# A change to a kernel

A Trainium2 kernel in raw Bass. Each change is traced through the code before it is run; then its result is given, and at the end why.

## The inputs

From the reference program:

~~~python
D_MODEL = 1024
BATCH = 1
SEQ = 1024
DEPTH = 2
GRID_W = 64
D_MIX = 1024
EPS = 1e-6
POOL_WIDTH = 256
POOL_WINDOWS = (2, 4, 8, 16)
POOL_GROUPS = 4
POOL_GDIM = POOL_WIDTH // POOL_GROUPS
ATTN_HEADS = 8
ATTN_KV_HEADS = 2
HEAD_DIM = 64
ATTN_GROUP = ATTN_HEADS // ATTN_KV_HEADS
ATTN_WIDTH = ATTN_HEADS * HEAD_DIM
KV_WIDTH = ATTN_KV_HEADS * HEAD_DIM
Q_BLOCK = 128
ROPE_THETA = 10000.0
GDN_HEADS = 4
GDN_DK = 64
GDN_DV = 64
GDN_QK_WIDTH = GDN_HEADS * GDN_DK
GDN_WIDTH = GDN_HEADS * GDN_DV
GDN_CONV = 5
GDN_CHUNK = 64
N_DIR = 2
D_FF = 2816
FFN_CONV = 3
IN_SIZES = (POOL_WIDTH, ATTN_WIDTH, KV_WIDTH, KV_WIDTH, GDN_QK_WIDTH, GDN_QK_WIDTH, GDN_WIDTH, GDN_WIDTH, N_DIR * GDN_HEADS, N_DIR * GDN_HEADS)
D_IN = sum(IN_SIZES)
kernel_name = "hybrid_pool_gqa_gdn_encoder"
_drawn_inputs = setup_inputs
def setup_inputs(seed: int = 0) -> dict:
    key = jax.random.key(seed)
    ks = jax.random.split(key, 20)
    f32 = jnp.float32
    nrm = lambda k, shape, scale: jax.random.normal(k, shape, f32) * scale
    x = jax.random.normal(ks[0], (BATCH, SEQ, D_MODEL), f32)
    pre_mix_norm = 1.0 + nrm(ks[1], (DEPTH, D_MODEL), 0.02)
    post_mix_norm = 1.0 + nrm(ks[2], (DEPTH, D_MODEL), 0.02)
    pre_ffn_norm = 1.0 + nrm(ks[3], (DEPTH, D_MODEL), 0.02)
    post_ffn_norm = 1.0 + nrm(ks[4], (DEPTH, D_MODEL), 0.02)
    w_in = nrm(ks[5], (DEPTH, D_MODEL, D_IN), D_MODEL ** -0.5)
    pool_w = nrm(ks[6], (DEPTH, POOL_GROUPS, POOL_GDIM, POOL_GDIM), POOL_GDIM ** -0.5)
    pool_scale = 1.0 + nrm(ks[7], (DEPTH, POOL_WIDTH), 0.1)
    q_norm = 1.0 + nrm(ks[8], (DEPTH, HEAD_DIM), 0.02)
    k_norm = 1.0 + nrm(ks[9], (DEPTH, HEAD_DIM), 0.02)
    gdn_conv = nrm(ks[10], (DEPTH, GDN_CONV, 2 * GDN_QK_WIDTH + GDN_WIDTH), GDN_CONV ** -0.5)
    gdn_a_log = jnp.log(jax.random.uniform(ks[11], (DEPTH, N_DIR, GDN_HEADS), f32, 1.0, 16.0))
    dt = jnp.exp(jax.random.uniform(ks[12], (DEPTH, N_DIR, GDN_HEADS), f32, jnp.log(0.001), jnp.log(0.1)))
    gdn_dt_bias = dt + jnp.log(-jnp.expm1(-dt))
    gdn_norm = 1.0 + nrm(ks[13], (DEPTH, GDN_DV), 0.02)
    w_out = nrm(ks[14], (DEPTH, D_MIX, D_MODEL), D_MIX ** -0.5)
    w_up = nrm(ks[15], (DEPTH, D_MODEL, 2 * D_FF), D_MODEL ** -0.5)
    ffn_conv = nrm(ks[16], (DEPTH, FFN_CONV, 2 * D_FF), FFN_CONV ** -0.5)
    w_down = nrm(ks[17], (DEPTH, D_FF, D_MODEL), D_FF ** -0.5)
    return {"x": x, "pre_mix_norm": pre_mix_norm, "post_mix_norm": post_mix_norm, "pre_ffn_norm": pre_ffn_norm, "post_ffn_norm": post_ffn_norm, "w_in": w_in, "pool_w": pool_w, "pool_scale": pool_scale, "q_norm": q_norm, "k_norm": k_norm, "gdn_conv": gdn_conv, "gdn_a_log": gdn_a_log, "gdn_dt_bias": gdn_dt_bias, "gdn_norm": gdn_norm, "w_out": w_out, "w_up": w_up, "ffn_conv": ffn_conv, "w_down": w_down}
def setup_inputs(seed=0):
    import zlib
    import numpy as np
    out = dict(_drawn_inputs(seed))
    spreads = {}
    factors = {'post_ffn_norm': 3.478, 'q_norm': 8.0, 'k_norm': 8.0, 'gdn_norm': 4.722}
    for name, (base, spread) in spreads.items():
        noise = np.random.default_rng([zlib.crc32(name.encode()), seed]).standard_normal(out[name].shape)
        drawn = base * np.exp(spread * noise) if base else spread * noise
        out[name] = __import__('jax').numpy.asarray(drawn.astype(out[name].dtype))
    for name, factor in factors.items():
        out[name] = (out[name] * factor).astype(out[name].dtype)
    return out
~~~

## The kernel

This version passes the check below. Parts that the changes do not touch are left out, as marked.

~~~python
from contextlib import ExitStack
import numpy as np
import concourse.bass as bass
from concourse import mybir
F32 = mybir.dt.float32
F32R = mybir.dt.float32r
ACT = mybir.ActivationFunctionType
ALU = mybir.AluOpType
AX = mybir.AxisListType
P = 128
DEPTH, T, D = 2, 1024, 1024
KT = D // P
HALF = T // 2
EPS = 1e-6
HD = 64
NQT = 4
NCH = 16
CH = 64
NDP = 4
FT = 22
PARTS = FT // 2
POOL_T, Q_T, K_T, V_T, GK_T, GQ_T, GV_T, Z_T = 0, 2, 6, 7, 8, 10, 12, 14
# ... lines 23 to 25 left out
MIX_T = 8
# ... lines 27 to 30 left out
RING = 3
# ... lines 32 to 36 left out
def _plan():
    uses, jobs, at = [0] * 4, [0] * 4, {}
    def add(name, pair, job, times=1):
        at[name] = (pair, uses[pair], jobs[pair])
# ... lines 41 to 46 left out
    def job(name):
        add(name, 2 + flip[0], True)
        flip[0] ^= 1
    for u in range(6, N_IN):
        add(("in", u), u % 2, False)
        for name in MIX_JOBS.get(u, []):
            job(name)
# ... lines 54 to 60 stand in the diff
        job(("gn", pr))
    for u in range(N_OUT):
        add(("out", u), u % 2, False)
# ... lines 64 to 71 left out
MIX_JOBS = {
    8: [("hn", 0)],
    9: [("hn", 1), ("hn", 2), "gp"],
    10: [("hn", 3), ("bc", 0), ("bc", 1)],
    11: [("hn", 4), ("bc", 2), ("bc", 3)],
    12: [("rope", 4), ("gram", 0), ("gram", 1)],
# ... lines 78 to 88 stand in the diff
    with ExitStack() as ctx:
        KB = 1024
        base = 1152
        R1, R2, R3, RW = base, base + 64 * KB, base + 128 * KB, base + 160 * KB
        RC = RW + 36 * KB
        cursor = [RC]
        def at(name, shape, dt, off):
            return nc.alloc_sbuf_tensor_at(name, shape, dt, offset=off)
        def small(name, shape, dt=F32):
            n = int(np.prod(shape[1:])) * 4
            off = cursor[0]
# ... lines 100 to 111 stand in the diff
        decayed = at("decayed", [P, NDP, CH], F32, R2 + 4 * KB * K_T + 2 * KB)
        v_new = at("v_new", [P, 2, NDP, CH], F32, R2 + 4 * KB * V_T)
        h = at("h", [P, KT, T], F32, R3)
        att = at("att", [P, NDP * NCH, CH], F32, R3)
        ng = at("ng", [P, NDP * NCH, CH], F32, R3 + 16 * KB)
        sys_ = at("sys", [P, CH, CH], F32, R3 + 16 * KB)
        tt = at("tt", [P, NDP * NCH, CH], F32, R3 + 16 * KB)
        of = at("of", [P, NDP, NCH, CH], F32, R3 + 16 * KB)
# ... lines 120 to 123 left out
        nsq, nacc, nrs, nxf = proj[:, 0:2, :], proj[:, 2, :], proj[:, 3, :], proj[:, 4:6, :]
# ... lines 125 to 136 left out
        ident, bones, perm = (cst[:, i * P:(i + 1) * P] for i in range(3))
        ones = cst[:, 3 * P:4 * P]
        selbc = cst[:, 4 * P:8 * P].rearrange("p (d m) -> p d m", d=NDP)
# ... lines 140 to 145 left out
        gb = small("gb", [P, T])
        gp = small("gp", [P, 8, NCH])
        glt = small("glt", [P, NCH, NDP])
        skb = small("skb", [P, NDP, NCH])
        skg = small("skg", [P, NDP, NCH])
        beta_i = small("beta_i", [P, CH])
        beta_n = small("beta_n", [P, CH])
        sneg = small("sneg", [P, 1])
# ... lines 154 to 165 stand in the diff
        assert cursor[0] <= 229368, cursor[0]
        ps = nc.alloc_psum_tensor("ps", [P, 8, HALF], F32)
        def sem(name):
            return ctx.enter_context(nc.semaphore(name))
# ... lines 170 to 176 left out
        unit_done = [sem(f"unit_done{s}") for s in range(RING)]
        pair_free = [sem(f"pair_free{q}") for q in range(4)]
# ... lines 179 to 184 stand in the diff
        sq_added = sem("sq_added")
        rs_ready = sem("rs_ready")
        xf_ready = sem("xf_ready")
# ... lines 188 to 214 left out
        t_back = sem("t_back")
# ... lines 216 to 227 left out
        y_ready = sem("y_ready")
        rinv_ready = sem("rinv_ready")
# ... lines 230 to 237 stand in the diff
        su_ready = sem("su_ready")
        st_ready = sem("st_ready")
        ot_ready = sem("ot_ready")
# ... lines 241 to 253 left out
        def pair_before(layer, name, extra=0):
            q, n, _ = USE[name]
            return pair_free[q], layer * PAIR_USES[q] + n + extra
        def job_at(layer, name, extra=0):
            q, _, n = USE[name]
            return job_done[q], layer * PAIR_JOBS[q] + n + extra + 1
        def pair_after(layer, name):
            return pair_before(layer, name, 1)
        def banks(name):
            q = USE[name][0]
            return ps[:, 2 * q:2 * q + 2, :].rearrange("p a t -> p (a t)")
        def bank(q, half):
# ... lines 266 to 271 stand in the diff
            return vec[:, bass.ds(V_FCONV + 3 * which * FT + 3 * f + tap, 1)]
        def down_jobs(layer, q, parts):
            return layer * PAIR_JOBS[q] + USE[("down", q - 2)][2] + 4 * parts
        def inst(dp, t):
            return dp * NCH + (t if dp < 2 else NCH - 1 - t)
        block = ctx.enter_context(nc.Block())
        @block.sync
        def _(sp):
# ... lines 280 to 289 left out
                sp.dma_start(stg[:, s, :], weights[bass.ds(row, 1)].rearrange("a p n -> (a p) n"))\
                  .then_inc(w_loaded[s], 16)
# ... lines 292 to 300 stand in the diff
                sp.dma_start(proj[:, 0:2, :], tables).then_inc(tab_in, 16)
                with sp.Fori(0, 4) as it:
# ... lines 303 to 307 left out
                for d in range(2):
                    sp.dma_start(b_dram[d], gb[32 * d:32 * d + 4, :]).then_inc(b_out, 16)
                sp.wait_ge(b_out, 32 * (layer + 1))
                sp.dma_start(beta_i[:], b_dram.rearrange("d r (c f) -> (d r c) f", f=CH)).then_inc(b_back, 16)
                for pr in range(2):
                    sp.wait_ge(*pair_after(layer, ("gram", pr)))
# ... lines 314 to 323 left out
                for d in range(2):
                    for e in range(2):
                        sp.dma_start(tt[64 * e:64 * e + 64, 32 * d:32 * d + 32, :],
                                     t_dram[d * 64 + e * 32:d * 64 + e * 32 + 32].rearrange("i p f -> p i f"))\
                          .then_inc(t_back, 16)
                sp.wait_ge(y_ready, 8 * (layer + 1))
# ... lines 330 to 332 left out
                sp.wait_ge(h_out, 32 * layer + 16)
# ... lines 334 to 340 stand in the diff
                    for j in range(RING):
                        load(layer, 1, 14 + j, it, RING)
                sp.wait_ge(h_out, 32 * layer + 32)
# ... lines 344 to 350 stand in the diff
        def _(pool):
# ... lines 352 to 356 left out
            def x_lo_tiles(layer, n, src):
                for k in range(1, KT, 2):
# ... lines 359 to 364 stand in the diff
                x_lo_tiles(layer, 0, lambda k: nxf[:, k % 2, :])
# ... lines 366 to 373 left out
                for j in range(1, CH - 1):
# ... lines 375 to 377 left out
                    for a in range(j + 1, CH, rows):
# ... lines 379 to 382 left out
                        if j == CH - 2:
                            pool.wait_ge(*pair_after(layer, ("in", 15)))
# ... lines 385 to 396 left out
                for gi in range(2):
# ... lines 398 to 413 left out
                    for r, S in ((slice(0, 64), B), (slice(64, P), A)):
# ... lines 415 to 420 left out
                        pool.tensor_tensor(S, S, edge[r, gi, 0:1].to_broadcast([64, T]), ALU.mult)
                        pool.drain()
# ... lines 423 to 428 stand in the diff
                for dp in range(NDP):
                    pool.tensor_tensor(kg[:, dp * NCH:(dp + 1) * NCH, :],
                                       proj[:, GK_T + dp % 2, :].rearrange("p (c f) -> p c f", f=CH),
# ... lines 432 to 434 left out
                    split_lo(layer, 1, u)
# ... lines 436 to 446 stand in the diff
                s, n = unit(stream, u, it, stride)
# ... lines 448 to 453 left out
            def square(layer, norm, k, src):
                act.wait_ge(sq_added, 32 * layer + 8 * norm + (k - 1 if norm or k >= 2 else 0))
                sq = late_work if norm == 3 else proj
# ... lines 457 to 463 stand in the diff
                act.wait_ge(s, v)
                act.activation(row, banks(name), ACT.Ln, scale=1.0 / D, bias=eps1[:, 0:1])\
                    .then_inc(pair_free[USE[name][0]], 1)
                act.drain()
                act.activation(row, row, ACT.Exp, scale=-0.5).then_inc(rs_ready, 1)
            def x_hi_norm(layer, sub):
                for k in range(KT):
                    act.wait_ge(xf_ready, 16 * layer + 8 * sub + k + 1)
# ... lines 472 to 474 left out
            with act.Fori(0, DEPTH) as layer:
# ... lines 476 to 590 left out
                vt = banks("vt").rearrange("p (a e f) -> p a e f", a=8, e=2)
                act.activation(va[:, :, 0, 0:HD], vt[:, :, 0, :], ACT.Copy)
# ... lines 593 to 598 stand in the diff
                    act.activation(prob[:, kt % 2, :], bank_pair(1 + kt % 2), ACT.Exp, scale=HD ** -0.5)\
                       .then_inc(prob_ready, 1)
                def first_of_next(n):
                    act.wait_ge(score_ready, 8 * n + 9)
                    act.wait_ge(pv_done, 8 * n + 7)
                    act.activation(prob[:, 0, :], bank_pair(1), ACT.Exp, scale=HD ** -0.5).then_inc(prob_ready, 1)
                def head(i, e, ahead):
# ... lines 606 to 619 left out
                    act.activation(rinv[r, :], rinv[r, :], ACT.Exp, scale=-1.0).then_inc(rinv_ready, 1)
# ... lines 621 to 627 left out
                for g in range(2):
                    s, v = job_at(layer, ("pool", g))
                    act.wait_ge(s, v)
                    act.activation(proj[:, POOL_T + g, :], banks(("pool", g)), ACT.Copy,
# ... lines 632 to 641 stand in the diff
                       .then_inc(pair_free[USE[("u", dp)][0]], 1)
# ... lines 643 to 645 left out
                for t in range(NCH):
# ... lines 647 to 661 stand in the diff
                    act.wait_ge(s, v)
                    r = of[:, 2 + g, :, :].rearrange("p c f -> p (c f)")
                    act.activation(r, banks(("gn", g)), ACT.Ln, scale=1.0 / HD, bias=eps1[:, 0:1])\
                       .then_inc(pair_free[USE[("gn", g)][0]], 1)
                    act.drain()
                    act.activation(r, r, ACT.Exp, scale=-0.5).then_inc(ors, 1)
                act.wait_ge(y_ready, 8 * (layer + 1))
# ... lines 669 to 672 left out
                for u in range(N_OUT):
# ... lines 674 to 678 left out
                    act.wait_ge(sq_added, 32 * layer + 8 + u - 1)
                    act.activation(nsq[:, u % 2, :], banks(("out", u)), ACT.Square).then_inc(sq_ready, 1)
# ... lines 681 to 716 left out
        def _(dve):
# ... lines 718 to 722 left out
            def wait_job(layer, name):
                dve.wait_ge(*job_at(layer, name))
            def norm_col(norm, k):
                return vec[:, V_NORM + 8 * norm + k:V_NORM + 8 * norm + k + 1]
            def add_squares(layer, norm, work):
                sq, acc = work[:, 0:2, :], work[:, 2, :]
                dve.wait_ge(sq_ready, 32 * layer + 8 * norm + 2)
                dve.tensor_tensor(acc, sq[:, 0, :], sq[:, 1, :], ALU.add).then_inc(sq_added, 2)
                for k in range(2, KT):
                    dve.drain()
                    dve.wait_ge(sq_ready, 32 * layer + 8 * norm + k + 1)
                    dve.tensor_tensor(acc, acc, sq[:, k % 2, :], ALU.add).then_inc(sq_added, 1)
# ... lines 735 to 738 left out
            def norm_x(layer, sub):
                dve.wait_ge(rs_ready, 4 * layer + 2 * sub + 1)
                for k in range(KT):
                    if k >= 2:
                        x_hi_before = 24 * layer + 16 * sub + k - 1
                        if k % 2 == 0:
                            x_lo_tile(layer, 2 * sub, k - 2, nxf[:, 0, :])
                            dve.drain()
# ... lines 747 to 752 stand in the diff
            def combine(layer, sub, rs):
                dve.wait_ge(rs_ready, 4 * layer + 2 * sub + 2)
                dve.wait_ge(h_back, 16 * (2 * layer + sub + 1))
# ... lines 756 to 773 stand in the diff
                    for j in range(RING):
# ... lines 775 to 778 left out
                        for n, tap in enumerate((0, 1, 3, 4)):
# ... lines 780 to 782 left out
                            ins = dve.scalar_tensor_tensor(tile[:, a:b], acc[:, a + tap - 2:b + tap - 2], w,
                                                           tile[:, a:b], ALU.mult, ALU.add)
                        ins.then_inc(pair_free[j], 1)
# ... lines 786 to 788 left out
                dve.tensor_scalar(u_, e_, 1.0, None, ALU.add).then_inc(gate_u, 1)
# ... lines 790 to 823 left out
                    tile, swapped = proj[:, HN_TILES[j], :], banks(("rope", j))
# ... lines 825 to 829 left out
                    dve.tensor_tensor(tile, tile, swapped, ALU.add).then_inc(free(("rope", j)), 1)
                def by_chunk(ap):
                    return ap.rearrange("p (c f) -> p c f", f=CH)
# ... lines 833 to 868 left out
                for pr in range(2):
                    dve.drain()
                    wait_job(layer, ("gram", pr))
                    for dp in (pr, 2 + pr):
                        i = slice(dp * NCH, (dp + 1) * NCH)
                        ins = dve.tensor_tensor(ng[:, i, :], by_chunk(banks(("gram", pr))), (ng if dp < 2 else att)[:, i, :], ALU.mult)
# ... lines 875 to 878 left out
                for pr in range(2):
                    wait_job(layer, ("kq", pr))
                    for dp in (pr, 2 + pr):
                        i = slice(dp * NCH, (dp + 1) * NCH)
                        ins = dve.tensor_tensor(att[:, i, :], by_chunk(banks(("kq", pr))), att[:, i, :], ALU.mult)
                    ins.then_inc(free(("kq", pr)), 1)
# ... lines 885 to 892 left out
                def q_lo_split(i, e, n):
                    r = slice(64 * e, 64 * e + 64)
# ... lines 895 to 905 stand in the diff
                                      mask8[0:8].unsqueeze(2).to_broadcast([8, 8, P]), ALU.mult).then_inc(mrow_ready, 1)
# ... lines 907 to 917 left out
                dve.tensor_copy(kb[64:72].rearrange("p e (a b) -> p (e a) b", b=P), ones[64:72, :].unsqueeze(1).to_broadcast([8, 16, P]))\
                   .then_inc(kv_ready, 1)
# ... lines 920 to 931 stand in the diff
                    dve.tensor_tensor(proj[r, bass.ds(Q_T + i, 1), :].rearrange("p a t -> p (a t)"),
# ... lines 933 to 958 stand in the diff
                dve.wait_ge(*pair_after(layer, ("u", NDP - 2)))
                dve.wait_ge(sc_exp, layer + 1)
                dve.memset(state[:, 0], 0.0).then_inc(st_ready, 1)
                for t in range(NCH):
# ... lines 963 to 966 left out
                    dve.tensor_tensor(v_new[:, t % 2], u_all[:, t], by_dp(0), ALU.subtract).then_inc(vnew_ready, 1)
                    if t < NCH - 1:
                        dve.wait_ge(su_ready, (NCH - 1) * layer + t + 1)
                        dve.tensor_tensor(state[:, (t + 1) % 2], decayed[:], by_dp(1), ALU.add).then_inc(st_ready, 1)
                dve.wait_ge(ot_out, NCH * (layer + 1))
                for gi in range(2):
                    dve.tensor_tensor(of[:, gi], of[:, gi], of[:, 2 + gi], ALU.add).then_inc(osum, 1)
                for k in (0, 2, 4):
                    x_lo_tile(layer, 1, k, proj[:, Y_TILES[k], :])
                for gi in range(2):
                    dve.wait_ge(ors, 2 * layer + gi + 1)
                    o = of[:, gi].rearrange("p c f -> p (c f)")
                    dve.scalar_tensor_tensor(o, o, vec[:, V_GN:V_GN + 1], of[:, 2 + gi].rearrange("p c f -> p (c f)"), ALU.mult, ALU.mult)
                    dve.drain()
                    dve.tensor_tensor(proj[:, Z_T + gi, :], proj[:, Z_T + gi, :], o, ALU.mult).then_inc(ygdn, 1)
# ... lines 982 to 988 stand in the diff
                def conv3(which, f, buf):
# ... lines 990 to 992 left out
                    dve.scalar_tensor_tensor(buf[:, 0:T - 1], acc[:, 1:T], ffn_tap(f, which, 2), buf[:, 0:T - 1], ALU.mult, ALU.add)\
                       .then_inc(pair_free[which], 1)
                def up_part(p, par, first=False):
                    for b in range(2):
# ... lines 997 to 1006 left out
                        dve.tensor_tensor(pr_[:, b, :], cg[:, b, :], cv[:, b, :], ALU.mult).then_inc(prod_done, 1)
# ... lines 1008 to 1028 left out
        def _(pe):
            def wait_free(layer, name, extra=0):
                pe.wait_ge(*pair_before(layer, name, extra))
# ... lines 1032 to 1056 left out
            def wide_job(layer, name, lhsT, rhs, owed_slot=None):
                wait_free(layer, name)
                q = USE[name][0]
                for half in range(2):
                    ins = pe.matmul(bank(q, half), lhsT, rhs[:, halves(half)], start=True, stop=True)
                    if half == 0 and owed_slot is not None:
                        ins.then_inc(unit_done[owed_slot], 1)
                ins.then_inc(job_done[q], 1)
            def per_head(products):
                for n, (lhsT, rhs, out, r) in enumerate(products):
                    if n == 0:
                        ins = pe.matmul(out[:], lhsT(2), rhs, start=True, stop=True)
                    else:
                        ins = pe.matmul(out[r], lhsT(1), rhs, start=True, stop=True)
                return ins
            def chunk_job(layer, name, operands, order=range(NCH)):
                wait_free(layer, name)
                q = USE[name][0]
                products = []
                for c in order:
                    for e in range(2):
                        r = slice(64 * e, 64 * e + 64)
# ... lines 1079 to 1091 stand in the diff
                    wait_free(layer, name)
                    q = USE[name][0]
                    for c in range(NCH):
                        for e in range(2):
                            ins = pe.matmul(bank(q, 0)[64 * e:64 * e + 64, 8 * c:8 * c + 8], gb[:, cols(c)], selt[:, e, :],
                                            start=True, stop=True)
                    ins.then_inc(job_done[q], 1)
                    return
                if name == "vt":
                    wait_free(layer, name)
                    q = USE[name][0]
                    pe.wait_ge(*pair_after(layer, ("in", IN_ORDER.index(V_T))))
                    for a in range(8):
                        ins = pe.matmul(bank(q, a // 4)[:, (a % 4) * P:(a % 4 + 1) * P], proj[:, V_T, a * P:(a + 1) * P], ident,
                                        start=True, stop=True)
                    ins.then_inc(job_done[q], 1)
                    return
                kind, j = name
                if kind == "hn":
                    pe.wait_ge(hsq_ready, 9 * layer + j + 1)
                    wide_job(layer, name, bones, wk[:, j % 3, :])
# ... lines 1113 to 1119 stand in the diff
                    chunk_job(layer, name, lambda r, c: (lambda n: proj[r, GK_T + j, cols(c, n)], proj[r, GK_T + j, cols(c)]))
                elif kind == "kq":
                    pe.wait_ge(hn_done, 9 * layer + 4)
                    chunk_job(layer, name, lambda r, c: (lambda n: proj[r, GK_T + j, cols(c, n)], proj[r, GQ_T + j, cols(c)]))
                elif kind in ("ktok", "vtok"):
                    t = (GK_T if kind == "ktok" else GV_T) + j
                    pe.wait_ge(silu_done, 6 * (layer + 1))
# ... lines 1127 to 1133 stand in the diff
                        project(layer, 0, j, j, it, RING, filling=0 if j == 0 else None)
                for u in range(6, N_IN):
# ... lines 1136 to 1142 stand in the diff
                    if pairs == 1 or qt >= 2:
                        pe.wait_ge(smax_used, 8 * n + qt - (pairs - 1))
                    for half in range(2):
                        ins = pe.matmul(bank(qt % pairs, half), qa[:, e, qt * P:(qt + 1) * P], ka[:, e, halves(half)], start=True, stop=True)
                    ins.then_inc(smax_ready, 1)
                def transpose_maxima(e, n):
                    pe.wait_ge(smax_used, 8 * n + 8)
                    pe.matmul(ps[0:8, 0, 0:P], nmax[:, e, :], ident, start=True, stop=True).then_inc(mt_ready, 1)
                def values(e, n, kt):
# ... lines 1152 to 1154 left out
                    for half in range(2):
                        ins = pe.matmul(bank(3, half), va[:, kt, e, :], prob[:, kt % 2, halves(half)], start=(kt == 0), stop=(kt == 7))
                    ins.then_inc(pv_done, 1)
# ... lines 1158 to 1182 left out
                pe.wait_ge(kv_ready, 2 * layer + 1)
                pe.wait_ge(*pair_after(layer, ("in", 15)))
# ... lines 1185 to 1195 stand in the diff
                with pe.Fori(0, NQT - 1) as i:
                    head(i, 0, False)
                    head(i, 1, False)
# ... lines 1199 to 1218 stand in the diff
                pairs = [(dp, slice(64 * e, 64 * e + 64), slice(dp * CH, (dp + 1) * CH)) for dp in range(NDP) for e in range(2)]
                for t in range(NCH):
                    if t >= 2:
                        pe.wait_ge(ot_out, NCH * layer + t - 1)
# ... lines 1223 to 1228 stand in the diff
                                  for dp, r, c in pairs]).then_inc(su_ready, 1)
# ... lines 1230 to 1247 stand in the diff
                        wait_free(layer, "gate", f)
                        project(layer, 1, u + 2 * b, 0, it, stride, filling=2 if (stride == 0 and b == 0) else None,
# ... lines 1250 to 1252 left out
                def down(p, par, u, it=0, stride=0, owed=False):
# ... lines 1254 to 1257 left out
                    for m in range(KT):
# ... lines 1259 to 1261 left out
                        for b in range(2):
                            if m == 0 and b == 1:
                                wait_weights(layer, 1, u + 1, it, stride)
                            for n, (w, x) in enumerate(((wh, 0), (wh, 1), (wl, 0))):
                                for half in range(2):
                                    ins = pe.matmul(bank(q, half), w[:, (u + b) % RING, c], hid[:, 2 * par + b, x, halves(half)],
# ... lines 1268 to 1284 left out
    bones = (p[:, None] // HD == p[None, :] // HD).astype(np.float32)
    perm = (p[:, None] == (p ^ 16)[None, :]).astype(np.float32)
    ones = np.ones((P, P), np.float32)
    selbc = np.zeros((P, NDP, P), np.float32)
# ... lines 1289 to 1303 left out
    axis, half, n = f // 32, f // 16 % 2, f % 16
# ... lines 1305 to 1322 left out
        cols = np.full(64, -1)
# ... lines 1324 to 1340 left out
    cols = _in_columns()
# ... lines 1342 to 1354 left out
    order = [up[:, i] for i in (0, FT, 1, FT + 1)]
# ... lines 1356 to 1406 left out
~~~

## The check

Each version is built for the chip and then run in the instruction-level simulator with its race detector on. The run must end, and the outputs must be finite and agree with the reference within bounds. A version can fail by a data race, a semaphore race, a deadlock, NaN or inf, wrong values, a read of memory that it has not written, or a refusal by the build. The simulator fills memory that was never written with NaN and refuses most reads of bytes that still belong to an earlier tile.

## Change 1, to the kernel above

~~~diff
--- before.py
+++ after.py
@@ -54,7 +54,6 @@
     for g in range(2):
         job(("pool", g))
     for dp in range(NDP):
-        job(("egq", dp))
         job(("u", dp))
         job(("w", dp))
     for pr in range(2):
@@ -78,11 +77,13 @@
     13: [("hn", 5), ("hn", 6), ("kq", 0), ("kq", 1)],
     14: [("rope", 5), ("rope", 6), ("ktok", 0), ("ktok", 1), ("hn", 7)],
     15: [("rope", 7), ("hn", 8), ("vtok", 0), ("vtok", 1), ("rope", 8)],
-    16: ["vt"],
+    16: ["vt", ("egq", 0), ("egq", 1), ("egq", 2), ("egq", 3)],
 }
 USE, PAIR_USES, PAIR_JOBS = _plan()
 HN_TILES = [GK_T, GK_T + 1, GQ_T, GQ_T + 1, K_T, Q_T, Q_T + 1, Q_T + 2, Q_T + 3]
 CONST_COLS = 9 * P + 24
+H_POOL = [1, 3, 5]
+H_VECTOR = [k for k in range(KT) if k not in H_POOL]
 PADW = 16
 OWED_SLOT = (N_OUT + 3) % RING
 def build(nc, x_in, weights, vecs, pool_w, consts, tables, edges_in, out, h_dram, n_dram, t_dram, b_dram):
@@ -100,12 +101,12 @@
             cursor[0] += (n + 31) // 32 * 32
             return at(name, shape, dt, off)
         xs = at("xs", [P, 2, KT, T], F32R, R1)
-        qg = at("qg", [P, NDP * NCH, CH], F32, R1 + 48 * KB)
+        qg = at("qg", [P, NDP * NCH, CH], F32, R1 + 32 * KB)
         pad = at("pad", [P, 2, T + 2 * PADW], F32, R1)
         tr = at("tr", [P, CH, CH], F32, R1 + 16 * KB)
         u_all = at("u_all", [P, NCH, NDP, CH], F32, R1)
         wt = at("wt", [P, NDP * NCH, CH], F32, R1 + 16 * KB)
-        kg = at("kg", [P, NDP * NCH, CH], F32, R1 + 32 * KB)
+        kg = at("kg", [P, NDP * NCH, CH], F32, R1 + 48 * KB)
         proj = at("proj", [P, 16, T], F32, R2)
         hid = at("hid", [P, 4, 2, T], F32R, R2)
         state = at("state", [P, 2, NDP, CH], F32, R2 + 4 * KB * K_T)
@@ -154,12 +155,9 @@
         eps1 = small("eps1", [P, 1])
         eps64 = small("eps64", [P, 1])
         nmax = small("nmax", [P, 2, 8])
-        pad_at = cursor[0]
-        bv = small("bv", [P, T])
-        kbg = small("kbg", [P, T])
-        egq = small("egq", [P, T])
-        wk = at("wk", [P, 3, T], F32, pad_at)
-        ocp = kbg
+        opnd = small("opnd", [P, 3, T])
+        wk = opnd
+        ocp = opnd[:, 1, :]
         started = small("started", [P, 3])
         TMP = 600
         tmp = small("solve_tmp", [P, TMP])
@@ -179,6 +177,8 @@
         job_done = {2: sem("job_done2"), 3: sem("job_done3")}
         h_in = sem("h_in")
         h_tiles = sem("h_tiles")
+        h_pool = sem("h_pool")
+        mixed = sem("mixed")
         h_out = sem("h_out")
         h_back = sem("h_back")
         sq_ready = sem("sq_ready")
@@ -230,8 +230,7 @@
         sc_ready = sem("sc_ready")
         sc_exp = sem("sc_exp")
         qg_ready = sem("qg_ready")
-        bv_ready = sem("bv_ready")
-        kbg_ready = sem("kbg_ready")
+        opnd_ready = sem("opnd_ready")
         kg_ready = sem("kg_ready")
         ws_ready = sem("ws_ready")
         vnew_ready = sem("vnew_ready")
@@ -266,6 +265,14 @@
             return ps[:, 2 * q + half, :]
         def halves(half):
             return slice(half * HALF, (half + 1) * HALF)
+        def h_tile(subs, k):
+            if k in H_POOL:
+                return h_pool, len(H_POOL) * subs + H_POOL.index(k) + 1
+            return h_tiles, len(H_VECTOR) * subs + H_VECTOR.index(k) + 1
+        def cols(c, n=1):
+            return slice(c * CH, (c + n) * CH)
+        def flat(ap):
+            return ap.rearrange("p a f -> p (a f)")
         def bank_pair(q):
             return ps[:, 2 * q:2 * q + 2, :].rearrange("p a t -> p (a t)")
         def ffn_tap(f, which, tap):
@@ -292,9 +299,10 @@
             with sp.Fori(0, DEPTH) as layer:
                 for u in range(RING):
                     load(layer, 0, u)
-                sp.wait_ge(h_tiles, 16 * layer + KT)
+                sp.wait_ge(h_tiles, 10 * layer + 5)
                 sp.dma_start(vec[:], vecs[bass.ds(layer, 1)].rearrange("a p n -> (a p) n")).then_inc(vec_in, 16)
                 sp.dma_start(pw[:].rearrange("p a n -> p (a n)"), pool_w[bass.ds(layer, 1)].rearrange("a p n -> (a p) n")).then_inc(vec_in, 16)
+                sp.wait_ge(xf_ready, 16 * layer + 8)
                 sp.dma_start(h_dram, h[:]).then_inc(h_out, 16)
                 sp.wait_ge(x_lo_odd, 12 * layer + 4)
                 sp.wait_ge(x_lo_even, 12 * layer + 4)
@@ -334,7 +342,7 @@
                 sp.dma_start(h[:], h_dram).then_inc(h_back, 16)
                 for u in range(RING, 13):
                     load(layer, 1, u)
-                sp.wait_ge(h_tiles, 16 * layer + 2 * KT)
+                sp.wait_ge(xf_ready, 16 * layer + 16)
                 sp.dma_start(h_dram, h[:]).then_inc(h_out, 16)
                 load(layer, 1, 13)
                 with sp.Fori(0, (N_S2 - 14) // RING) as it:
@@ -344,7 +352,8 @@
                 sp.wait_ge(hid_lo, FT * layer + FT)
                 sp.wait_ge(hid_hi, FT * layer + FT)
                 sp.dma_start(h[:], h_dram).then_inc(h_back, 16)
-            sp.wait_ge(h_tiles, 16 * DEPTH + KT)
+            for k in H_VECTOR[-1], H_POOL[-1]:
+                sp.wait_ge(*h_tile(2 * DEPTH, k))
             sp.dma_start(out, h[:]).then_inc(out_done, 16)
             sp.wait_ge(out_done, 16)
         @block.gpsimd
@@ -359,6 +368,10 @@
                     pool.wait_ge(x_hi, 24 * layer + 8 * n + k + 1)
                     pool.tensor_tensor(xs[:, 1, k, :], src(k), xs[:, 0, k, :].bitcast(F32), ALU.subtract)\
                         .then_inc(x_lo_odd, 1)
+            def add_mixed(layer, sub):
+                for n, k in enumerate(H_POOL):
+                    pool.wait_ge(mixed, 3 * (2 * layer + sub) + n + 1)
+                    pool.tensor_tensor(h[:, k, :], h[:, k, :], proj[:, MIX_T + k, :], ALU.add).then_inc(h_pool, 1)
             with pool.Fori(0, DEPTH) as layer:
                 for u in range(2):
                     split_lo(layer, 0, u)
@@ -423,6 +436,7 @@
                         ins = pool.tensor_tensor(tile[r], S, tile[r], ALU.subtract)
                     ins.then_inc(pooled, 1)
                 pool.drain()
+                pool.wait_ge(y_ready, 8 * (layer + 1))
                 pool.wait_ge(sc_exp, layer + 1)
                 for pr in range(2):
                     pool.wait_ge(*pair_after(layer, ("ktok", pr)))
@@ -436,11 +450,13 @@
                 x_lo_tiles(layer, 1, lambda k: proj[:, Y_TILES[k], :])
                 for u in range(2, 10):
                     split_lo(layer, 1, u)
+                add_mixed(layer, 0)
                 x_lo_tiles(layer, 2, lambda k: nxf[:, k % 2, :])
                 split_lo(layer, 1, 10)
                 with pool.Fori(0, (N_S2 - 11) // RING) as it:
                     for j in range(RING):
                         split_lo(layer, 1, 11 + j, it, RING)
+                add_mixed(layer, 1)
         @block.scalar
         def _(act):
             def split_hi(layer, stream, u, it=0, stride=0):
@@ -457,7 +473,7 @@
                 act.activation(sq[:, k % 2, :], src, ACT.Square).then_inc(sq_ready, 1)
             def squares_of_h(layer, sub):
                 for k in range(KT):
-                    act.wait_ge(h_tiles, 16 * layer + 8 * sub + k + 1)
+                    act.wait_ge(*h_tile(2 * layer + sub, k))
                     square(layer, 2 * sub, k, h[:, k, :])
             def rsqrt_row(layer, name, row=nrs):
                 s, v = job_at(layer, name)
@@ -593,6 +609,11 @@
                 act.activation(va[:, :, 1, HD:P], vt[:, :, 1, :], ACT.Copy).then_inc(pair_free[USE["vt"][0]], 1)
                 for part in range(2):
                     q_hi_split(0, 1, part)
+                for dp in range(NDP):
+                    s, v = job_at(layer, ("egq", dp))
+                    act.wait_ge(s, v)
+                    act.activation(flat(qg[:, dp * NCH:(dp + 1) * NCH, :]), banks(("egq", dp)), ACT.Exp)\
+                       .then_inc(pair_free[USE[("egq", dp)][0]], 1)
                 def probabilities(n, kt):
                     act.wait_ge(score_ready, 8 * n + kt + 1)
                     act.wait_ge(pv_done, 8 * n + kt - 1 if kt else 8 * n)
@@ -632,10 +653,6 @@
                                    scale=vec[:, V_PSCALE + g:V_PSCALE + g + 1])\
                        .then_inc(pair_free[USE[("pool", g)][0]], 1)
                 for dp in range(NDP):
-                    s, v = job_at(layer, ("egq", dp))
-                    act.wait_ge(s, v)
-                    act.wait_ge(qg_ready, 4 * layer + dp)
-                    act.activation(egq[:], banks(("egq", dp)), ACT.Exp).then_inc(pair_free[USE[("egq", dp)][0]], 1)
                     s, v = job_at(layer, ("u", dp))
                     act.wait_ge(s, v)
                     act.activation(u_all[:, :, dp, :], banks(("u", dp)).rearrange("p (c f) -> p c f", f=CH), ACT.Copy)\
@@ -647,15 +664,14 @@
                     act.wait_ge(ot_ready, NCH * layer + t + 1)
                     for d, c in ((0, t), (1, NCH - 1 - t)):
                         ins = act.activation(of[:, 2 * d:2 * d + 2, c, :],
-                                             ps[:, 2 + t % 2, 128 * d:128 * d + 128].rearrange("p (a f) -> p a f", f=CH),
+                                             ps[:, 2 + 2 * d:4 + 2 * d, (t % 2) * CH:(t % 2 + 1) * CH],
                                              ACT.Copy)
                     ins.then_inc(ot_out, 1)
                 for u in range(2):
                     split_hi(layer, 1, u)
-                osq = (kbg, bv)
                 for g in range(2):
                     act.wait_ge(osum, 2 * layer + g + 1)
-                    act.activation(osq[g][:], of[:, g, :, :].rearrange("p c f -> p (c f)"), ACT.Square)\
+                    act.activation(opnd[:, g, :], of[:, g, :, :].rearrange("p c f -> p (c f)"), ACT.Square)\
                        .then_inc(osq_ready, 1)
                 for g in range(2):
                     s, v = job_at(layer, ("gn", g))
@@ -747,6 +763,8 @@
                         else:
                             dve.wait_ge(x_hi, x_hi_before)
                             dve.wait_ge(x_lo_odd, 12 * layer + 8 * sub + (k - 1) // 2)
+                    if k in H_POOL:
+                        dve.wait_ge(*h_tile(2 * layer + sub, k))
                     dve.scalar_tensor_tensor(nxf[:, k % 2, :], h[:, k, :], norm_col(2 * sub, k), nrs, ALU.mult, ALU.mult)\
                        .then_inc(xf_ready, 1)
                 x_lo_tile(layer, 2 * sub, KT - 2, nxf[:, 0, :])
@@ -756,18 +774,20 @@
                 for k in range(KT + 1):
                     if k < KT:
                         m = proj[:, MIX_T + k, :]
-                        dve.scalar_tensor_tensor(m, m, norm_col(2 * sub + 1, k), rs, ALU.mult, ALU.mult)
-                    dve.drain()
-                    if k > 0:
+                        ins = dve.scalar_tensor_tensor(m, m, norm_col(2 * sub + 1, k), rs, ALU.mult, ALU.mult)
+                        if k in H_POOL:
+                            ins.then_inc(mixed, 1)
+                    if k > 0 and k - 1 not in H_POOL:
+                        dve.drain()
                         dve.tensor_tensor(h[:, k - 1, :], h[:, k - 1, :], proj[:, MIX_T + k - 1, :], ALU.add)\
                            .then_inc(h_tiles, 1)
             dve.memset(eps1[:], EPS).then_inc(consts_made, 1)
             dve.memset(eps64[:], EPS * HD).then_inc(consts_made, 1)
             dve.wait_ge(consts_in, 32)
             dve.wait_ge(h_in, 16)
-            dve.memset(started[:, 0:1], 0.0).then_inc(h_tiles, KT)
+            dve.memset(started[:, 0:1], 0.0).then_inc(h_tiles, len(H_VECTOR))
+            dve.memset(started[:, 2:3], 0.0).then_inc(h_pool, len(H_POOL))
             with dve.Fori(0, DEPTH) as layer:
-                add_squares(layer, 0, proj)
                 dve.wait_ge(vec_in, 32 * (layer + 1))
                 norm_x(layer, 0)
                 with dve.Fori(0, 2) as it:
@@ -895,11 +915,13 @@
                     dve.wait_ge(q_hi, n + 1)
                     dve.tensor_tensor(qb[0:64, e, :], proj[r, bass.ds(Q_T + i, 1), :].rearrange("p a t -> p (a t)"),
                                       qa[r, e, :].bitcast(F32), ALU.subtract).then_inc(q_lo, 1)
-                def maxima(e, n, pairs=1):
-                    for qt in range(8):
+                def maxima(e, n, pairs=1, first=0, last=8):
+                    for qt in range(first, last):
                         b = 2 * (qt % pairs)
                         dve.wait_ge(smax_ready, 8 * n + qt + 1)
                         dve.reduce_max(nmax[:, e, qt:qt + 1], ps[:, b:b + 2, :], AX.XY, negate=True).then_inc(smax_used, 1)
+                    if last < 8:
+                        return
                     dve.wait_ge(mt_ready, n + 1)
                     dve.tensor_tensor(qb[64:72, e, :].rearrange("p (a b) -> p a b", b=P),
                                       ps[0:8, 0, 0:P].unsqueeze(1).to_broadcast([8, 8, P]),
@@ -920,12 +942,13 @@
                 def head(i, e, ahead):
                     n = 8 * layer + 2 * i + e
                     if ahead >= 1:
-                        maxima(1 - e, n + 1)
+                        maxima(1 - e, n + 1, first=2)
                     dve.drain()
                     dve.wait_ge(pv_done, 8 * n + 8)
                     dve.tensor_copy(ocp[:], bank_pair(3)).then_inc(o_copied, 1)
                     if ahead >= 2:
                         q_lo_split(i + 1, e, n + 2)
+                        maxima(e, n + 2, last=2)
                     r = slice(64 * e, 64 * e + 64)
                     dve.drain()
                     dve.wait_ge(rinv_ready, n + 1)
@@ -933,26 +956,36 @@
                                       ocp[r, :], rinv[r, :], ALU.mult).then_inc(y_ready, 1)
                 maxima(0, 8 * layer, pairs=2)
                 q_lo_split(0, 1, 8 * layer + 1)
+                maxima(1, 8 * layer + 1, last=2)
                 with dve.Fori(0, NQT - 1) as i:
                     head(i, 0, 2)
                     head(i, 1, 2)
                 head(NQT - 1, 0, 1)
                 head(NQT - 1, 1, 0)
+                dve.drain()
                 dve.wait_ge(pooled, 2 * (layer + 1))
-                for dp in range(NDP):
-                    pr = dp % 2
-                    dve.wait_ge(*pair_after(layer, ("egq", dp)))
-                    dve.tensor_tensor(qg[:, dp * NCH:(dp + 1) * NCH, :], by_chunk(proj[:, GQ_T + pr, :]), by_chunk(egq[:]), ALU.mult)\
-                       .then_inc(qg_ready, 1)
-                    if dp >= 1:
-                        wait_job(layer, ("w", dp - 1))
-                    dve.tensor_tensor(by_chunk(bv[:]), by_chunk(proj[:, GV_T + pr, :]),
-                                      gp[:, dp, :].unsqueeze(2).to_broadcast([P, NCH, CH]), ALU.mult).then_inc(bv_ready, 1)
-                    dve.tensor_tensor(by_chunk(kbg[:]), by_chunk(proj[:, GK_T + pr, :]),
-                                      skb[:, dp, :].unsqueeze(2).to_broadcast([P, NCH, CH]), ALU.mult).then_inc(kbg_ready, 1)
+                def operand(i):
+                    dp = i // 2
+                    src, by = ((GK_T, skb), (GV_T, gp))[i % 2 == 0]
+                    dve.tensor_tensor(by_chunk(opnd[:, i % 3, :]), by_chunk(proj[:, src + dp % 2, :]),
+                                      by[:, dp, :].unsqueeze(2).to_broadcast([P, NCH, CH]), ALU.mult).then_inc(opnd_ready, 1)
+                def w_out(dp):
                     wait_job(layer, ("w", dp))
                     dve.tensor_copy(wt[:, dp * NCH:(dp + 1) * NCH, :], by_chunk(banks(("w", dp))))\
                        .then_inc(free(("w", dp)), 1)
+                for i in range(2 * NDP):
+                    if i >= 3:
+                        if i % 2 == 0:
+                            w_out((i - 3) // 2)
+                        else:
+                            wait_job(layer, ("u", (i - 3) // 2))
+                    operand(i)
+                for dp in (2, 3):
+                    for half in range(2):
+                        k = 2 * (dp - 2) + half
+                        q = qg[:, k * NCH:(k + 1) * NCH, :]
+                        dve.tensor_tensor(q, by_chunk(proj[:, GQ_T + k % 2, :]), q, ALU.mult).then_inc(qg_ready, 1)
+                    w_out(dp)
                 def by_dp(b):
                     return ps[:, b, 0:NDP * CH].rearrange("p (a f) -> p a f", f=CH)
                 dve.wait_ge(*pair_after(layer, ("u", NDP - 1)))
@@ -982,7 +1015,6 @@
                 x_lo_tile(layer, 1, 6, proj[:, Y_TILES[6], :])
                 add_squares(layer, 1, proj)
                 combine(layer, 0, nrs)
-                add_squares(layer, 2, proj)
                 norm_x(layer, 1)
                 dve.wait_ge(h_out, 32 * layer + 32)
                 dve.memset(proj[:, MIX_T:MIX_T + KT, :], 0.0)
@@ -1079,13 +1111,19 @@
                         lhsT, rhs = operands(r, c)
                         products.append((lhsT, rhs, bank(q, c // 8)[:, (c % 8) * CH:(c % 8 + 1) * CH], r))
                 per_head(products).then_inc(job_done[q], 1)
-            def cols(c, n=1):
-                return slice(c * CH, (c + n) * CH)
-            def flat(ap):
-                return ap.rearrange("p a f -> p (a f)")
             def norm_sum(layer, name, norm, acc, owed_slot=None):
                 pe.wait_ge(sq_added, 32 * layer + 8 * norm + 8)
                 wide_job(layer, name, ones, acc, owed_slot)
+            def squares_sum(layer, name, norm):
+                wait_free(layer, name)
+                q = USE[name][0]
+                for k in range(KT):
+                    pe.wait_ge(sq_ready, 32 * layer + 8 * norm + k + 1)
+                    for half in range(2):
+                        ins = pe.matmul(bank(q, half), ones, proj[:, k % 2, halves(half)], start=(k == 0), stop=(k == KT - 1))
+                        if half == (k < KT - 1):
+                            ins.then_inc(sq_added, 1)
+                ins.then_inc(job_done[q], 1)
             def mix_job(layer, name):
                 if name == "gp":
                     pe.wait_ge(gates_done, layer + 1)
@@ -1113,7 +1151,7 @@
                 elif kind == "rope":
                     pe.wait_ge(hn_done, 9 * layer + j + 1)
                     wide_job(layer, name, perm, proj[:, HN_TILES[j], :])
-                elif kind == "bc":
+                elif kind in ("bc", "egq"):
                     wide_job(layer, name, selbc[:, j, :], gb)
                 elif kind == "gram":
                     pe.wait_ge(hn_done, 9 * layer + 2)
@@ -1127,7 +1165,7 @@
                     chunk_job(layer, name, lambda r, c: (lambda n: proj[r, t, cols(c, n)], ident[r, r]))
             pe.wait_ge(consts_in, 32)
             with pe.Fori(0, DEPTH) as layer:
-                norm_sum(layer, "norm0", 0, nacc)
+                squares_sum(layer, "norm0", 0)
                 with pe.Fori(0, 2) as it:
                     for j in range(RING):
                         wait_free(layer, ("in", j), it)
@@ -1136,7 +1174,8 @@
                     wait_free(layer, ("in", u))
                     project(layer, 0, u, u % 2)
                     for name in MIX_JOBS.get(u, []):
-                        mix_job(layer, name)
+                        if name[0] != "egq":
+                            mix_job(layer, name)
                 def raw_maxima(e, n, qt, pairs=1):
                     if qt == 0:
                         pe.wait_ge(q_hi, n + 1)
@@ -1185,11 +1224,12 @@
                 pe.wait_ge(*pair_after(layer, ("in", 16)))
                 for qt in range(8):
                     raw_maxima(0, 8 * layer, qt, pairs=2)
+                    if qt >= 4:
+                        mix_job(layer, ("egq", qt - 4))
                 transpose_maxima(0, 8 * layer)
                 pe.wait_ge(kv_ready, 2 * layer + 2)
-                pe.wait_ge(*pair_after(layer, "vt"))
-                pe.wait_ge(*pair_after(layer, ("rope", 8)))
-                pe.wait_ge(*pair_after(layer, ("vtok", 1)))
+                pe.wait_ge(*pair_after(layer, ("egq", 2)))
+                pe.wait_ge(*pair_after(layer, ("egq", 3)))
                 pe.wait_ge(q_lo, 8 * layer + 1)
                 pe.wait_ge(mrow_ready, 8 * layer + 1)
                 scores(0, 0)
@@ -1199,20 +1239,20 @@
                 head(NQT - 1, 0, False)
                 head(NQT - 1, 1, True)
                 pe.wait_ge(y_ready, 8 * (layer + 1))
-                pe.wait_ge(t_back, 64 * (layer + 1))
                 for g in range(2):
                     pe.wait_ge(vec_in, 32 * (layer + 1))
                     pe.wait_ge(pooled, 2 * layer + g + 1)
                     wide_job(layer, ("pool", g), pw[:, g, :], proj[:, POOL_T + g, :])
+                pe.wait_ge(t_back, 64 * (layer + 1))
                 for dp in range(NDP):
-                    d = dp // 2
-                    wide_job(layer, ("egq", dp), selbc[:, dp, :], gb)
-                    pe.wait_ge(bv_ready, NDP * layer + dp + 1)
+                    v, k = opnd[:, 2 * dp % 3, :], opnd[:, (2 * dp + 1) % 3, :]
+                    pe.wait_ge(opnd_ready, 8 * layer + 2 * dp + 1)
                     chunk_job(layer, ("u", dp), lambda r, t: (lambda n: flat(tt[r, inst(dp, t):inst(dp, t) + n, :]),
-                                                                bv[r, cols(inst(dp, t) % NCH)]),
-                              order=range(NCH) if d == 0 else range(NCH)[::-1])
-                    pe.wait_ge(kbg_ready, NDP * layer + dp + 1)
-                    chunk_job(layer, ("w", dp), lambda r, c: (lambda n: kbg[r, cols(c, n)], tt[r, dp * NCH + c, :]))
+                                                              v[r, cols(inst(dp, t) % NCH)]),
+                              order=range(NCH) if dp < 2 else range(NCH)[::-1])
+                    pe.wait_ge(opnd_ready, 8 * layer + 2 * dp + 2)
+                    chunk_job(layer, ("w", dp), lambda r, c: (lambda n: k[r, cols(c, n)], tt[r, dp * NCH + c, :]))
+                pe.wait_ge(*pair_after(layer, ("u", NDP - 1)))
                 pe.wait_ge(*pair_after(layer, ("w", NDP - 1)))
                 pe.wait_ge(kg_ready, NDP * (layer + 1))
                 pe.wait_ge(qg_ready, NDP * (layer + 1))
@@ -1223,6 +1263,9 @@
                     pe.wait_ge(st_ready, NCH * layer + t + 1)
                     per_head([(lambda n, dp=dp, r=r: flat(wt[r, inst(dp, t):inst(dp, t) + n, :]), state[r, t % 2, dp, :], ps[:, 0, c], r)
                               for dp, r, c in pairs]).then_inc(ws_ready, 1)
+                    o = slice((t % 2) * CH, (t % 2 + 1) * CH)
+                    for dp, r, c in pairs:
+                        pe.matmul(ps[r, 2 + dp, o], state[r, t % 2, dp, :], qg[r, inst(dp, t), :], start=True, stop=False)
                     pe.wait_ge(vnew_ready, NCH * layer + t + 1)
                     if t < NCH - 1:
                         per_head([(lambda n, dp=dp, r=r: flat(kg[r, inst(dp, t):inst(dp, t) + n, :]), v_new[r, t % 2, dp, :], ps[:, 1, c], r)
@@ -1230,18 +1273,17 @@
                     else:
                         pe.matmul(ps[:, 1, 0:CH], flat(kg[0:64, 0:2, :]), v_new[0:64, t % 2, 0, :], start=True, stop=True)
                     for dp, r, c in pairs:
-                        pe.matmul(ps[r, 2 + t % 2, c], state[r, t % 2, dp, :], qg[r, inst(dp, t), :], start=True, stop=False)
-                        ins = pe.matmul(ps[r, 2 + t % 2, c], v_new[r, t % 2, dp, :], att[r, inst(dp, t), :], start=False, stop=True)
+                        ins = pe.matmul(ps[r, 2 + dp, o], v_new[r, t % 2, dp, :], att[r, inst(dp, t), :], start=False, stop=True)
                     ins.then_inc(ot_ready, 1)
                 for gi in range(2):
                     pe.wait_ge(osq_ready, 2 * layer + gi + 1)
-                    wide_job(layer, ("gn", gi), bones, (kbg, bv)[gi])
+                    wide_job(layer, ("gn", gi), bones, opnd[:, gi, :])
                 pe.wait_ge(ot_out, NCH * (layer + 1))
                 for u in range(N_OUT):
                     wait_free(layer, ("out", u))
                     project(layer, 1, u, u % 2, filling=1 if u == 0 else None)
                 norm_sum(layer, "comb0", 1, nacc)
-                norm_sum(layer, "norm1", 2, nacc)
+                squares_sum(layer, "norm1", 2)
                 def up_part(p, u, it=0, stride=0, owed=False, last_owes=False):
                     for b in range(2):
                         f = 2 * p + b
~~~

### Trace

1. Hunks in order.
- `_plan`/`MIX_JOBS`: the four `egq` jobs move behind `vt`; pairs 2/3 still alternate.
- `H_POOL`/`H_VECTOR`: tiles 1, 3, 5 of `h` go to the Pool engine.
- `qg` moves to R1+32K, `kg` to R1+48K.
- `bv`, `kbg`, `egq` become `opnd[P,3,T]`; `wk` and `ocp` alias it.
- Semaphores `h_pool`, `mixed`, `opnd_ready` appear; `bv_ready` and `kbg_ready` go.
- Sync waits become `10*layer+5`, `xf_ready`, and a final `h_tile` pair.
- Pool gains `add_mixed` and a `y_ready` wait before `kg`.
- Scalar: `egq` Exp goes early into `qg`; output reads move from bank `2 + t % 2` to banks `2+2d:4+2d`, column half `t % 2`.
- Vector: `norm_x` and `combine` handle pool tiles, `maxima` is split, operands form a ring of three, `qg` is multiplied in place.
- PE: `squares_sum`, early `egq`, new u/w operands, and the qg matmuls of the recurrence move ahead of the `vnew_ready` wait, into banks `2+dp`.

2. Tile counts of `h`. The start gives `h_tiles` 5 and `h_pool` 3. Each combine adds 5 and 3. `h_tile(2*layer+sub, k)` asks 5·subs+idx+1 or 3·subs+idx+1: for layer 1, sub 0, k=3 that is h_pool 3·2+1+1=8, and two combines have brought it to 9. Sync's `10 * layer + 5` agrees. Pool's first `h_pool` increment follows a `mixed` wait, which the vector engine signals after its own +3, so the two incrementers are ordered.

3. `combine`: is a product read before it lands? For k=1, `h[0]` is added after `dve.drain()`. Tile 1 is left to Pool, whose `mixed` count 1 rides on the product instruction. The second combine asks 3·1+n+1. Pool's read of `proj[:, MIX_T + k, :]` precedes the later memset of that region, because `norm_x` waits `h_tile` for k=1, 3, 5. The stores of `h` wait for `xf_ready` 8 or 16, which follows those waits.

4. `squares_sum` counts. For k=0..6 `half == 1` carries `sq_added`; for k=7, `half == 0` carries it and half 1 carries `job_done`. The total is 8, as `add_squares` gave (2+6). Scalar's square k waits for k−1, so slot k%2 is rewritten only after matmul k−2 is complete. k=2 waits 1, k=7 waits 6. This holds.

5. Early `egq`. PE does the four jobs at qt 4..7 while the maxima use pairs 0 and 1. egq2 waits for egq0's Exp, egq3 for egq1's. Scalar needs only `job_at`. Scores wait for the frees of egq 2 and 3, which cover both pairs and every earlier use. Nothing waits in a circle. The Exp writes into R1+32K follow PE's last stream-0 projection, since matmuls complete in program order. The vector engine has no direct wait on those Exps, yet `pv_done` comes from PE after PE waited for them. The places of the attention buffers are in lines left out; the old `kg` was written at R1+32K without waiting for the heads, which suggests that the region is free.

6. `opnd` ring. Even i selects `(GV_T, gp)`, odd i `(GK_T, skb)`. i=3 overwrites operand 0 after u0; i=4 overwrites operand 1 after `w_out(0)`; i=5 after u1; i=6 after `w_out(1)`; i=7 after u2. PE uses slots 2dp%3 and (2dp+1)%3: for dp=2, slots 1 and 2, holding operands 4 and 5. w1 needs w0's free, given at i=4, which needs only w0. w3 needs `w_out(2)`, which stands after operand 7. No deadlock. Could `skb` be unordered here? The producer of `skb` is in lines left out, so that stays open.

7. Split `maxima`. Before the loop, qt 0..1 for n=1; then head (i,0) takes first=2 of n+1 and last=2 of n+2. Head (3,0) gets its first two from head (2,0), head (3,1) from head (2,1). Every qt is consumed once, in order. PE's head body is partly left out, so its issue points are not fully seen.

8. Recurrence, accumulation groups. The start matmul of each (dp, e) writes `ps[r, 2 + dp, o]`, a distinct bank × quadrant pair. The PSUM page of the Trainium skill says that `first_mm` clears bits over the whole bank on the quadrants written. Only the other column half of the same dp shares that region, and its group closed at t−1. The sums survive. Bank 4/5 frees: PE waits `pair_after` for both u3 and w3 first.

9. Recurrence, who touches banks 2..5 at one time? Scalar at step t−1 waits `ot_ready` t, then runs two activations that read `ps[:, 2 + 2 * d:4 + 2 * d, ...]`: banks 2, 3, then 4, 5, all partitions. PE at step t waits:
 - `if t >= 2: pe.wait_ge(ot_out, NCH * layer + t - 1)`, so only steps 0..t−2 have been read;
 - `st_ready` t+1, from the vector engine's state add, which needs `su_ready` of step t−1. PE issues that before the output matmul that signals `ot_ready`, and Scalar is not involved.
 
 Then PE issues ws into bank 0 and at once the qg matmuls into banks 2..5. With t=1 there is no `ot_out` wait at all: PE writes bank 2, columns 64..127, while Scalar may be reading bank 2, columns 0..63, of t=0. With t=8, `ot_out` ≥ 7 leaves step 7's read open. With t=15, `ot_out` ≥ 14 leaves step 14's read open.

10. Does disjointness of columns save it? The skill's PSUM page says that a TensorE write and a ScalarE read of one bank × quadrant raise `PSUM_COLLISION` even at disjoint columns, and that guarding must go by bank × quadrant. The old code put step t in bank `2 + t % 2`, so reader and writer sat in different banks; the new code alternates column halves within the same bank. The new position, ahead of the `vnew_ready` wait, also brings the write closer to the read. `vnew_ready` would not order Scalar either.

11. The tail is sound. gn jobs wait `osq_ready`, which follows Scalar's last copies, and the `out` units wait for `ot_out` 16.

12. Weighing. Bookkeeping of `h`, the squares, the ring and the job order closes, with two hidden spots (R1 tenants, `skb`). The fault followed to its end is the unordered access to banks 2..5 between Scalar's read of step t−1 and PE's write of step t, from t=1 of the first layer. It should be reported as a PSUM bank conflict before any output is compared. The doubt is whether the detector counts disjoint columns of one bank; if it does not, the version probably passes.

Verdict before the run: it fails with a data race (chance of passing: 33 in 100).

### Result

The version failed with a data race.

~~~text
PsumBankConflict: PSUM bank conflict (core 0): PE WRITE(ps) and the earlier Activation READ(ps) both use PSUM bank 2, partitions 0-31, and nothing orders them: the earlier instruction is Activation instruction #220 and engine PE is only synchronized with Activation instructions through #217.
Prior Instruction I-1905 : ACT Activation wait:S[ot_ready]>=R[Activation_tmp_1265] out=[dt.float32@of_66_set:[[4096, 128], [1024, 2], [1, 64]]] in=[dt.float32@ps_set+1024:[[4096, 128], [512, 2], [1, 64]], 0, 1, 0] func=ActivationFunctionType.Copy 
Current Instruction I-6317 :  PE Matmult out=[dt.float32@ps_set+1088:[[4096, 64], [1, 64]]] in=[dt.float32@qg_50_set+64:[[4096, 64], [1, 64]], dt.float32@state_58_set+256:[[512, 64], [1, 64]]] start_tensor_calc=True stop_tensor_calc=False tile_size=(64, 64) tile_position=(0, 0) 
~~~

## Trying a fix

Step 9 found it. PE's write at `ps_set+1088` is bank 2, column 64, step t=1; Activation #220's read at `ps_set+1024` is step 0. PE, synchronized only through #217, needs `ot_out` to count t steps before its `qg` matmuls; waiting there leaves the `ws` products free.

~~~diff
--- before.py
+++ after.py
@@ -1259,10 +1259,9 @@
                 pairs = [(dp, slice(64 * e, 64 * e + 64), slice(dp * CH, (dp + 1) * CH)) for dp in range(NDP) for e in range(2)]
                 for t in range(NCH):
-                    if t >= 2:
-                        pe.wait_ge(ot_out, NCH * layer + t - 1)
                     pe.wait_ge(st_ready, NCH * layer + t + 1)
                     per_head([(lambda n, dp=dp, r=r: flat(wt[r, inst(dp, t):inst(dp, t) + n, :]), state[r, t % 2, dp, :], ps[:, 0, c], r)
                               for dp, r, c in pairs]).then_inc(ws_ready, 1)
                     o = slice((t % 2) * CH, (t % 2 + 1) * CH)
+                    pe.wait_ge(ot_out, NCH * layer + t)
                     for dp, r, c in pairs:
                         pe.matmul(ps[r, 2 + dp, o], state[r, t % 2, dp, :], qg[r, inst(dp, t), :], start=True, stop=False)
~~~

At step t the new wait covers Scalar's reads of steps 0 to t−1, so all banks 2 to 5 are free. Scalar's last such read needs only `ot_ready` t, already signalled by PE, so no circle arises; t=0 asks for the previous layers' total. The main risk is a second fault after this point: the tile handover through `mixed` and `h_pool`, or layer 1 reusing `opnd` and `qg`, partly resting on left-out lines. Chance of passing: 83 in 100.

The patched version passed the check.

The run confirms that one wait is enough: the patched version passed. It was not run on a chip. The patch cures the fault, since PE now writes no bank from 2 to 5 before Scalar has read step t−1 there. It gives up the overlap of that read with PE's `qg` matmuls and with all that PE issues behind them; the `ws` products stay ahead of it. The remaining hunks were not tested one by one.

## Why change 1 failed

Guarding goes by bank and quadrant, not by column: the message states it, and so does the PSUM page of the Trainium skill. That page measures a TensorE write against a ScalarE read as an error even at disjoint columns, so a chip whose accesses overlapped would be harmed too. The first kernel had the same late wait, but `ps[r, 2 + t % 2, c]` put neighbouring steps in different banks.

The trace in hindsight. The forecast was right. Step 9 decided it: it named the late `ot_out` wait and t=1 as the first open case. Step 10 brought the rule that disjoint columns do not help.

The result settles the doubt in step 12: the checker does count disjoint columns of one bank as a conflict.

The statement in step 9 that Scalar is not involved in `st_ready` rested partly on vector lines left out of the recurrence; the reported conflict agrees with it. Steps 5 (tenants of R1), 6 (the producer of `skb`) and 7 (PE's head body) also left points open to unseen lines. The patched version keeps those parts unchanged, so they did not fail the check there.

To carry over. When a change moves double-buffered PSUM output from alternating banks to alternating columns of one bank, check that each matmul write is ordered after the other engine's read of the previous step in that bank and quadrant; a wait that lags two steps is enough only where neighbouring steps use different banks or different quadrants.
